# A change to a kernel

A Trainium2 kernel in raw Bass. Each change is traced through the code before it is run; then its result is given, and at the end why.

## The inputs

From the reference program:

~~~python
D_MODEL = 1024
BATCH = 1
SEQ = 512
DEPTH = 1
DEC_BATCH = 8
DEC_SEQ = 1
PAST_LEN = 4096
PAGE_SIZE = 128
D_CONV = D_MODEL
CONV_K = 31
GLA_HEADS = 4
GLA_DK = D_MODEL // 2
GLA_DV = D_MODEL
GLA_HK = GLA_DK // GLA_HEADS
GLA_HV = GLA_DV // GLA_HEADS
GLA_RANK = 16
GLA_TAU = 16.0
GLA_CHUNK = 64
D_FF = ((8 * D_MODEL // 3 + 255) // 256) * 256
N_ADA = 9
EPS = 1e-6
IN_SPLITS = (D_CONV, D_CONV, GLA_DK, GLA_DK, GLA_DV, GLA_DV, GLA_RANK, D_MODEL, D_MODEL)
N_IN = sum(IN_SPLITS)
kernel_name = 'hybrid_conformer_gla_decoder_step'
_drawn_inputs = setup_inputs
def setup_inputs(seed: int = 0) -> dict:
    key = jax.random.key(seed)
    ks = jax.random.split(key, 40)
    def nrm(k, shape, scale):
        return jax.random.normal(k, shape, dtype=jnp.float32) * scale
    def gain(k, shape):
        return 1.0 + nrm(k, shape, 0.02)
    L = DEPTH
    return {
        'x_prompt': nrm(ks[0], (BATCH, SEQ, D_MODEL), 1.0),
        'x_sample': nrm(ks[1], (DEC_BATCH, DEC_SEQ, D_MODEL), 1.0),
        'c_prompt': nrm(ks[2], (BATCH, D_MODEL), 1.0),
        'c_sample': nrm(ks[3], (DEC_BATCH, D_MODEL), 1.0),
        'state_conv': nrm(ks[4], (L, DEC_BATCH, CONV_K - 1, D_CONV), 0.5),
        'state_gla': nrm(ks[5], (L, DEC_BATCH, GLA_HEADS, GLA_HK, GLA_HV), 0.5),
        'w_ada': nrm(ks[6], (L, D_MODEL, N_ADA * D_MODEL), 0.5 * D_MODEL ** -0.5),
        'b_ada': nrm(ks[7], (L, N_ADA * D_MODEL), 0.01),
        'norm_ffn1': gain(ks[8], (L, D_MODEL)),
        'ffn1_gate': nrm(ks[9], (L, D_MODEL, D_FF), D_MODEL ** -0.5),
        'ffn1_up': nrm(ks[10], (L, D_MODEL, D_FF), D_MODEL ** -0.5),
        'ffn1_down': nrm(ks[11], (L, D_FF, D_MODEL), D_FF ** -0.5),
        'norm_mix': gain(ks[12], (L, D_MODEL)),
        'w_in': nrm(ks[13], (L, D_MODEL, N_IN), D_MODEL ** -0.5),
        'conv_w': nrm(ks[14], (L, CONV_K, D_CONV), CONV_K ** -0.5),
        'conv_b': nrm(ks[15], (L, D_CONV), 0.02),
        'conv_ln_g': gain(ks[16], (L, D_CONV)),
        'conv_ln_b': nrm(ks[17], (L, D_CONV), 0.02),
        'w_conv_out': nrm(ks[18], (L, D_CONV, D_MODEL), D_CONV ** -0.5),
        'w_alpha': nrm(ks[19], (L, GLA_RANK, GLA_DK), GLA_RANK ** -0.5),
        'b_alpha': nrm(ks[20], (L, GLA_DK), 0.1),
        'gla_norm': gain(ks[21], (L, GLA_DV)),
        'w_gla_out': nrm(ks[22], (L, GLA_DV, D_MODEL), GLA_DV ** -0.5),
        'w_out': nrm(ks[23], (L, D_MODEL, D_MODEL), D_MODEL ** -0.5),
        'norm_ffn2': gain(ks[24], (L, D_MODEL)),
        'ffn2_gate': nrm(ks[25], (L, D_MODEL, D_FF), D_MODEL ** -0.5),
        'ffn2_up': nrm(ks[26], (L, D_MODEL, D_FF), D_MODEL ** -0.5),
        'ffn2_down': nrm(ks[27], (L, D_FF, D_MODEL), D_FF ** -0.5),
        'norm_final': gain(ks[28], (D_MODEL,)),
        'w_ada_final': nrm(ks[29], (D_MODEL, 2 * D_MODEL), 0.5 * D_MODEL ** -0.5),
        'b_ada_final': nrm(ks[30], (2 * D_MODEL,), 0.01),
    }
def setup_inputs(seed=0):
    import zlib
    import numpy as np
    out = dict(_drawn_inputs(seed))
    spreads = {}
    factors = {'norm_ffn1': 8.0,
     'conv_b': 8.0,
     'conv_ln_g': 64.0,
     'conv_ln_b': 64.0,
     'gla_norm': 64.0,
     'norm_ffn2': 22.698,
     'norm_final': 7.582,
     'b_ada_final': 4.214}
    for name, (base, spread) in spreads.items():
        noise = np.random.default_rng([zlib.crc32(name.encode()), seed]).standard_normal(out[name].shape)
        drawn = base * np.exp(spread * noise) if base else spread * noise
        out[name] = __import__('jax').numpy.asarray(drawn.astype(out[name].dtype))
    for name, factor in factors.items():
        out[name] = (out[name] * factor).astype(out[name].dtype)
    return out
~~~

## The kernel

This version passes the check below. Parts that the changes do not touch are left out, as marked.

~~~python
from contextlib import ExitStack
import numpy as np
import concourse.bass as bass
from concourse import mybir
F32 = mybir.dt.float32
F32R = mybir.dt.float32r
BF16 = mybir.dt.bfloat16
U16 = mybir.dt.uint16
ALU = mybir.AluOpType
ACT = mybir.ActivationFunctionType
AX_X = mybir.AxisListType.X
P = 128
D = 1024
KT = D // P
NP = 512
NS = 8
N = NP + NS
HALF = N // 2
FF = 2816
TAPS = 31
# ... lines 21 to 32 left out
VECS = ["norm_ffn1", "norm_mix", "norm_ffn2", "norm_final", "conv_b", "conv_ln_g", "conv_ln_b",
        "gla_norm", "b_alpha"]
VROW = {name: 8 * j for j, name in enumerate(VECS)}
NVEC = 8 * 8 + 4
TAPS_AT = [1, 2, 1, 1, 2, 0, 1, 2, 1, 2, 2, 0]
# ... lines 38 to 47 stand in the diff
        self.base, self.per, self.i = base, per, i
    def __add__(self, k):
        return Lin(self.base + k, self.per, self.i)
    def half(self):
        return Lin(self.base // 2, self.per // 2, self.i)
    def value(self, mul=1, add=0):
        v = self.base * mul + add
        return v if self.i is None else self.i * (self.per * mul) + v
class Chain:
    def __init__(self, eng, sem):
        self.eng, self.sem, self.n = eng, sem, Lin(0)
# ... lines 59 to 68 left out
        self.eng.wait_ge(self.sem, self.n.value(add=-back))
# ... lines 70 to 75 left out
    with eng.Fori(0, count - peel) as i:
        yield i, peel
# ... lines 78 to 84 stand in the diff
    at, n = {}, 0
    for name, units in ([(f"{w}1_{g}", u) for g in range(3) for w, u in (("up", GROUPS[g] * 2), ("down", 8))]
                        + [("conv", 16), ("alr", 4), ("qk", 8), ("v", 8), ("gates", 24),
# ... lines 88 to 92 left out
def decoder_step(nc, a, o):
    at, UNITS = plan()
    A = {k: v for k, v in a.items()}
    with ExitStack() as ctx:
        def sb(name, shape, dt=F32):
            return ctx.enter_context(nc.sbuf_tensor(name, shape, dt))
        def overlay(*views):
            out = []
            for name, shape, dt in views[:-1]:
                with nc.sbuf_tensor(name, shape, dt) as t:
                    out.append(t)
            name, shape, dt = views[-1]
            out.append(sb(name, shape, dt))
            return out
        def sem(name):
            return ctx.enter_context(nc.semaphore(name))
# ... lines 109 to 137 left out
        SB = wk("SB").rearrange("p (c n) -> p c n", c=NC)
        ST = wk("ST").rearrange("p (b n) -> p b n", b=NS)
# ... lines 140 to 156 stand in the diff
        cw = sb("cw", [P, TAPS * KT])
# ... lines 158 to 167 stand in the diff
        walpha, alr = work[0:RANK, 0:HEADS * DK], work[0:RANK, HEADS * DK:HEADS * DK + N]
        x_rows = x[0:NS, 0:4, :].rearrange("p a n -> p (a n)")
        vs, km = x_rows[:, 0:D], x_rows[:, D:2 * D].rearrange("p (b n) -> p b n", b=NS)
        x_rows_d = nc.dram_tensor("x_rows_d", [NS, 4 * N], F32, kind="Internal").ap()
        ysrow = d[0:NS, 0:2, :].rearrange("p a n -> p (a n)")[:, 0:D]
        crow = rows[0:9, 0:D]
        xsrow = rows[0:NS, D:2 * D]
        vrow = rows[0:NVEC, 2 * D:2 * D + P]
        brow = rows[0:NADA, 2 * D + P:2 * D + 2 * P]
        cwrow = rows[0:TAPS * 4, 2 * D + 2 * P:2 * D + 4 * P].rearrange("p (g n) -> p g n", g=2)
        srow = convs[0:120, 0:2 * D].rearrange("p (g n) -> p g n", g=2)
        sT = convs[:, 2 * D:].rearrange("p (t b j) -> p t b j", t=KT, b=NS)
        def ada_slot(m):
            slot = m.base % 2
            loads = (m + (-ADA0 - slot)).half() + (ADA0 + 5) // 6 + 1
            return raw_a[:, slot], s_araw[slot], loads.value(16)
        def first_slot(i):
            slot = i % 6
            return raw_a[:, slot] if slot < 2 else raw_w[:, slot - 2], s_araw[slot], 16 * (i // 6 + 1)
        pu = [ctx.enter_context(nc.psum_tensor(f"pu{p}", [P, 2, 512], F32)) for p in range(2)]
        pg = ctx.enter_context(nc.psum_tensor("pg", [P, 4, 512], F32))
# ... lines 189 to 193 left out
        s_hi, s_lo, s_done = sem("w_hi_ready"), sem("w_lo_ready"), sem("unit_done")
        s_evac = [sem("even_unit_out_of_psum"), sem("odd_unit_out_of_psum")]
# ... lines 196 to 205 stand in the diff
        s_hf, s_hh, s_h = sem("h_full"), sem("h_hi_ready"), sem("h_split")
        s_ln = sem("conv_tiles_added")
# ... lines 208 to 245 left out
        def _(sp):
            def cols(w, c, k=KT, r0=0):
                v = w[r0:r0 + k * P, :].rearrange("(k p) n -> p k n", p=P)
                return v[:, :, bass.ds(c if isinstance(c, int) else sp.snap(c), 256)]
            def load(n, slot, src, k=KT):
                if n.i is not None or n.base >= 4:
                    sp.wait_ge(s_lo, n.value(add=-2))
                    sp.sem_inc(s_free, 1)
                sp.dma_start(raw[:, slot, 0:k, :], src).then_inc(s_raw[slot], 16)
            def pair(n, w, c, c2=None, k=KT, r0=0):
                load(n, 0, cols(w, c, k, r0), k)
                w2, c2 = c2 if c2 is not None else (w, c + 256)
                load(n + 2, 1, cols(w2, c2, k, r0), k)
            def ffn(which):
                wg, wu, wd = (A[f"ffn{which}_{w}"][0] for w in ("gate", "up", "down"))
                for g in range(3):
                    r0 = sum(GROUPS[:g]) * P
                    n0 = at[f"up{which}_{g}"]
                    for i, k in bodies(sp, GROUPS[g] // 2, n0 == 0):
                        c = r0 if i is None else i * 256 + (r0 + 256 * k)
# ... lines 266 to 271 stand in the diff
                pair(Lin(at["conv"], 4, i), w_in, i * 256 + W_IN["cb"], (w_in, i * 256 + W_IN["ca"]))
            pair(Lin(at["alr"]), w_in, W_IN["a"], (w_in, W_IN["a"]))
            for name, w, c in (("qk", w_in, W_IN["q"]), ("v", w_in, W_IN["v"])):
                with sp.Fori(0, 2) as i:
# ... lines 276 to 284 left out
            for a, b in ((0, 4), (4, 6), (6, 8)):
                sp.wait_ge(s_ye, b)
                sp.dma_start(yp[:, :, a * P:b * P], ytok[:, :, a * P:b * P]).then_inc(s_fin, 16)
            sp.wait_ge(s_yse, 1)
            sp.dma_start(o["y_sample"].rearrange("b t d -> (b t) d"), ysrow).then_inc(s_fin, 16)
            sp.wait_ge(s_fin, 64)
# ... lines 291 to 298 stand in the diff
            def first_load(i):
                if i >= 6:
                    pool.wait_ge(s_ad, i - 5)
                dst, s_loaded, _ = first_slot(i)
                v = w_ada.rearrange("(k p) n -> p k n", p=P)
                pool.dma_start(dst, v[:, :, FIRST[i] * 256:FIRST[i] * 256 + 256]).then_inc(s_loaded, 16)
            nc.gpsimd.memset(ident[:], 0.0).then_inc(s_const, 1)
            nc.gpsimd.memset(ones[:], 1.0).then_inc(s_const, 1)
            pool.wait_ge(s_const, 1)
            nc.gpsimd.affine_select(out=ident[:], in_=ident[:], compare_op=ALU.not_equal, fill=1.0,
# ... lines 309 to 318 stand in the diff
            nc.gpsimd.memset(masks[:], 0.0).then_inc(s_const, 1)
            n = CONSTS_SMALL + 1
            pool.wait_ge(s_const, n)
            for l, h in enumerate(LEVELS):
                v = masks[:, l, :].rearrange("p (b e t) -> p b e t", e=2, t=h)
                nc.gpsimd.memset(v[:, :, 1, :], 1.0).then_inc(s_const, 1)
                n += 1
                for base, step in ((0, 1), (h - 1, -1)):
                    pool.wait_ge(s_const, n)
                    nc.gpsimd.affine_select(out=v, in_=v, compare_op=ALU.is_ge, fill=0.0, base=base,
                                            pattern=[[-step * 2 * h, P // (2 * h)], [0, 2], [0, h]],
                                            channel_multiplier=step).then_inc(s_const, 1)
                    n += 1
            nc.gpsimd.affine_select(out=masks[:, 7, :], in_=masks[:, 7, :], compare_op=ALU.not_equal,
# ... lines 333 to 339 stand in the diff
            with pool.Fori(0, 4) as i:
                for j in range(2):
                    ada_load(Lin(36 + j, 2, i), A["w_ada_final"], i * 512 + 256 * j)
            pool.dma_start(o["conv_s"][0, :, 0:TAPS - 2, :], A["state_conv"][0, :, 1:TAPS - 1, :]
                           ).then_inc(s_cpy, 16)
            pool.wait_ge(s_te, 5)
            pool.wait_ge(s_tp, 3 + KT)
            rows_st = A["state_conv"][0].rearrange("(g b) j f -> g (b j) f", g=2)
            for g in range(2):
                pool.dma_start(convs[0:120, g * D:(g + 1) * D], rows_st[g]).then_inc(s_ld["st"], 16)
            st_in = A["state_gla"][0].rearrange("b h k v -> h k b v")
            st_out = o["gla_s"][0].rearrange("b h k v -> h k b v")
            pool.wait_ge(s_done, at["conv"])
            pool.dma_start(walpha, A["w_alpha"][0]).then_inc(s_ld["wa"], 16)
# ... lines 354 to 357 left out
            pool.dma_start(o["conv_p"][0, 0], flat(sg[:])[0:TAPS - 1, 0:D]).then_inc(s_cst, 16)
# ... lines 359 to 383 left out
        def _(pe):
            mm = nc.tensor.matmul
            def weights_and_psum(n, p):
                pe.wait_ge(s_lo, n.value(add=1))
                if n.i is not None or n.base >= 2:
                    pe.wait_ge(s_evac[p], n.half().value())
            def unit(n, p, hi, lo, k_tiles=KT, ready=None, done=1):
                weights_and_psum(n, p)
                for k in range(k_tiles):
# ... lines 393 to 398 left out
                    for j, (w, m) in enumerate(((w_hi, hi), (w_hi, lo), (w_lo, hi))):
                        for e in range(2):
                            last = mm(pu[p][:, e, 0:HALF], w[p][:, k, :], m[:, k, e * HALF:(e + 1) * HALF],
                                      start=(k == 0 and j == 0), stop=(k == k_tiles - 1 and j == 2))
                last.then_inc(s_done, done)
            def unit_pair(n, hi, lo, s, v, between=None):
                for p in range(2):
                    weights_and_psum(n + p, p)
                for k in range(KT):
                    pe.wait_ge(s, v + k + 1)
                    if k == 1 and between is not None:
                        between()
                    for p in range(2):
                        for j, (w, m) in enumerate(((w_hi, hi), (w_hi, lo), (w_lo, hi))):
                            for e in range(2):
                                last = mm(pu[p][:, e, 0:HALF], w[p][:, k, :], m[:, k, e * HALF:(e + 1) * HALF],
                                          start=(k == 0 and j == 0), stop=(k == KT - 1 and j == 2))
                        if k == KT - 1:
# ... lines 417 to 429 stand in the diff
                    pe.wait_ge(s_mod, m.value(add=-1))
                pe.wait_ge(s_ar, m.value(1, 1))
# ... lines 432 to 443 left out
                pe.wait_ge(s_sq, KT * (q + 1))
                sums(sg[:, 1, :], ps, start=False).then_inc(s_ss, 1)
# ... lines 446 to 486 stand in the diff
                    pe.wait_ge(s_td if t % 2 else s_te, (2 + t // 2 - 2) if t % 2 == 0 else t // 2 - 1)
                for c in range(4):
                    last = nc.tensor.transpose(pu[t % 4 // 2][:, t % 2, c * P:(c + 1) * P],
                                               xtok[:, c, t * P:(t + 1) * P], ident[:])
                last.then_inc(s_tp, 1)
            pe.wait_ge(s_ld["xs"], 16)
            for t in range(KT):
                last = nc.tensor.transpose(pg[:, 0, NS * t:NS * t + NS], xsrow[:, t * P:(t + 1) * P], ident[0:NS, 0:NS])
            last.then_inc(s_tp, 1)
            pe.wait_ge(s_ld["vec"], 16 * len(VECS))
            pe.wait_ge(s_ld["b"], 32)
            pe.wait_ge(s_ld["cw"], 32)
            nc.tensor.transpose(pg[:, 1, 0:NVEC], vrow, ident[0:NVEC, 0:NVEC])
            nc.tensor.transpose(pg[:, 1, NVEC:NVEC + NADA], brow, ident[0:NADA, 0:NADA])
            for g in range(2):
# ... lines 502 to 507 stand in the diff
            first_transpose(0)
            first_ada(2)
            first_transpose(1)
            pe.wait_ge(s_te, 5)
            norm_sums(0, pu[1])
            for i in range(3, ADA0):
                first_ada(i)
                first_transpose(i - 1)
            def rest():
                first_transpose(ADA0 - 1)
                pe.wait_ge(s_const, CONSTS)
            def ffn(which):
                def ada_part(c, m, i):
                    if which == 1:
                        (ada_transpose if c % 2 else ada)(Lin(m + c // 2, 2, i))
                for g in range(3):
                    n0 = at[f"up{which}_{g}"]
# ... lines 525 to 542 left out
            def state_transposes(t0):
                pe.wait_ge(s_ld["st"], 32)
# ... lines 545 to 731 left out
        def _(act):
            af = nc.scalar.activation
            chain = Chain(act, s_ac)
            def split_hi(n, p, slot):
                act.wait_ge(s_raw[slot], n.half().half().value(16, 16))
                nc.scalar.copy(w_hi[p][:], raw[:, slot, :, p * P:(p + 1) * P]).then_inc(s_hi, 1)
            def step(n, more=True):
                act.wait_ge(s_done, n.value(1, 1))
# ... lines 740 to 772 stand in the diff
                if t.i is not None or t.base >= 2:
                    act.wait_ge(s_sqf, t.value(add=KT * q - 1))
                if s is not None:
                    act.wait_ge(s, t.value(add=v + 1))
                af(sg[:, t.base % 2, :], tile(src, t.value()), ACT.Square).then_inc(s_sq, 1)
# ... lines 778 to 783 left out
            def modulate(j, sc, sh, tiles=range(KT)):
                for t in tiles:
                    act.wait_ge(s_xn, KT * j + t + 1)
                    full = sg[:, t % 2, 0:NP]
                    af(full, full, ACT.Identity, bias=mod[:, 8 * sh + t, 0:1], scale=mod[:, 8 * sc + t, 0:1]
                       ).then_inc(s_hf, 1)
                    act.wait_ge(s_hf, KT * j + t + 1)
                    nc.scalar.copy(h_hi[:, t, 0:NP], full).then_inc(s_hh, 1)
            act.dma_start(crow[0:1, :], A["c_prompt"]).then_inc(s_ld["c"], 16)
            act.dma_start(crow[1:9, :], A["c_sample"]).then_inc(s_ld["c"], 16)
# ... lines 794 to 851 stand in the diff
                    for i, k0 in bodies(act, GROUPS[g] // 2, n0 == 0):
                        for c in range(4):
                            n = Lin(n0 + 4 * k0 + c, 4, i)
# ... lines 855 to 859 left out
                            else:
                                act.wait_ge(s_evac[c % 2], n.half().value(1, 1))
# ... lines 862 to 864 left out
                    n0 = at[f"down{which}_{g}"]
# ... lines 866 to 881 left out
            def conv_units(i, n0, per):
                for c in range(4):
                    n = Lin(n0 + c, per, i)
                    step(n)
                    if c < 2:
                        if i is not None:
                            act.wait_ge(s_evac[c], n.half().value())
# ... lines 889 to 899 left out
            act.wait_ge(s_done, n + 1)
            for e in (1, 0):
                nc.scalar.copy(alr[:, e * HALF:(e + 1) * HALF], pu[0][0:RANK, e, 0:HALF]).then_inc(s_evac[e], 2)
            for c in range(2):
                act.wait_ge(s_raw[1], Lin(n).half().half().value(16, 16))
# ... lines 905 to 1013 left out
            def o_roots(h):
# ... lines 1015 to 1019 left out
                af(lb[:, h:h + 2, :], lb[:, h:h + 2, :], ACT.Exp, scale=-0.5).then_inc(s_om, 1)
            o_roots(0)
            for i, k in bodies(act, 2, 1):
# ... lines 1023 to 1026 left out
                for c in range(4):
# ... lines 1028 to 1033 left out
                    nc.scalar.copy(tile(o_hi, t.value()), tile(qk, t.value())).then_inc(s_oh, 1)
            with act.Fori(0, 2) as i:
                for c in range(4):
                    step(Lin(at["ygla"] + c, 4, i))
                    act.wait_ge(s_mf, i * 4 + (c + 1))
                    nc.scalar.copy(tile(h_hi, i * 4 + c), sg[:, c % 2, :]).then_inc(s_mh, 1)
# ... lines 1040 to 1052 left out
            nc.scalar.copy(ysrow.rearrange("p (e n) -> p e n", e=2), pu[0][0:NS, :, :]).then_inc(s_yse, 1)
        @block.vector
        def _(dve):
# ... lines 1056 to 1058 left out
            def split_lo(n, p, slot):
                dve.wait_ge(s_raw[slot], n.half().half().value(16, 16))
                dve.wait_ge(s_hi, n.value(1, 1))
                V.tensor_tensor(w_lo[p][:], raw[:, slot, :, p * P:(p + 1) * P], w_hi[p][:].bitcast(F32),
                                ALU.subtract).then_inc(s_lo, 1)
            def step(n, more=True):
                dve.wait_ge(s_done, n.value(1, 1))
                if more:
                    c = n.base % 4
                    split_lo(n + 2, c % 2, ((c + 2) // 2) % 2)
            def psum(p):
                return pu[p][:, :, 0:HALF]
            def part(j):
# ... lines 1072 to 1086 stand in the diff
                bias = vt[:, NVEC + 2 * m:NVEC + 2 * m + 2].unsqueeze(2).to_broadcast([P, 2, 10])
                V.tensor_tensor(mod[:, 2 * m:2 * m + 2, :], pg[:, i % 2, 0:20].rearrange("p (t c) -> p t c", t=2),
# ... lines 1089 to 1106 left out
            def add_square(q, t):
                dve.wait_ge(s_sq, t.value(add=KT * q + 1))
                if t.i is None and t.base == 0:
                    V.tensor_copy(sg[:, 2, :], sg[:, 0, :]).then_inc(s_sqf, 1)
                else:
                    dve.wait_ge(s_sqf, t.value(add=KT * q))
                    V.tensor_tensor(sg[:, 2, :], sg[:, 2, :], sg[:, t.base % 2, :], ALU.add).then_inc(s_sqf, 1)
            def last_square(q):
                dve.wait_ge(s_sqf, KT * (q + 1) - 1)
                dve.sem_inc(s_sqf, 1)
# ... lines 1117 to 1130 left out
            def first_tiles(t):
                for k in (t, t + 1):
                    if k >= 2:
                        dve.wait_ge(s_h, k - 1)
                    V.tensor_tensor(sg[:, k % 2, 0:NP], x[:, k, 0:NP], sg[:, 3, 0:NP], ALU.mult).then_inc(s_xn, 1)
                two = slice(t, t + 2)
                rs = sg[:, 3, NP:N].unsqueeze(1).to_broadcast([P, 2, NS])
                chain.link(V.tensor_tensor(hs[:, two, :], x[:, two, NP:N], rs, ALU.mult))
                chain.link(V.tensor_tensor(hs[:, two, :], hs[:, two, :], part(SC1)[:, two, 1:9], ALU.mult))
                chain.link(V.tensor_tensor(hs[:, two, :], hs[:, two, :], part(SH1)[:, two, 1:9], ALU.add))
                chain.link(V.tensor_copy(h_hi[:, two, NP:N], hs[:, two, :]))
                V.tensor_tensor(h_lo[:, two, NP:N], hs[:, two, :], h_hi[:, two, NP:N].bitcast(F32), ALU.subtract)
                for k in (t, t + 1):
                    dve.wait_ge(s_hh, k + 1)
                    V.tensor_tensor(h_lo[:, k, 0:NP], sg[:, k % 2, 0:NP], h_hi[:, k, 0:NP].bitcast(F32),
                                    ALU.subtract).then_inc(s_h, 1)
            def modulate(j, sc, sh, final=False):
                rstd(j + 1)
                dve.wait_ge(s_rstd, j + 1)
                def samples():
                    rs = sg[:, 3, NP:N].unsqueeze(1).to_broadcast([P, KT, NS])
                    chain.link(V.tensor_tensor(hs[:], x[:, :, NP:N], rs, ALU.mult))
                    chain.link(V.tensor_tensor(hs[:], hs[:], part(sc)[:, :, 1:9], ALU.mult))
                    if final:
                        V.tensor_tensor(x[:, :, NP:N], hs[:], part(sh)[:, :, 1:9], ALU.add).then_inc(s_ys, 1)
                    else:
                        chain.link(V.tensor_tensor(hs[:], hs[:], part(sh)[:, :, 1:9], ALU.add))
                        chain.link(V.tensor_copy(h_hi[:, :, NP:N], hs[:]))
                        V.tensor_tensor(h_lo[:, :, NP:N], hs[:], h_hi[:, :, NP:N].bitcast(F32), ALU.subtract)
                def normed(t):
                    if final and t >= 2:
                        dve.wait_ge(s_yn, t - 1)
                    if not final and t >= 2:
                        dve.wait_ge(s_h, KT * j + t - 1)
                    V.tensor_tensor(sg[:, t % 2, 0:NP], x[:, t, 0:NP], sg[:, 3, 0:NP], ALU.mult).then_inc(s_xn, 1)
                def staged(t):
                    dve.wait_ge(s_yt, t + 2)
                    V.tensor_copy(ytok[:, :, t * P:(t + 1) * P], pg[:, t % 4, :].rearrange("p (c n) -> p c n", c=4)
                                  ).then_inc(s_ye, 1)
                normed(0)
                for t in range(KT):
                    if t + 1 < KT:
                        normed(t + 1)
                    if t == 0:
                        samples()
                    if final:
                        staged(t)
                    if not final:
                        dve.wait_ge(s_hh, KT * j + t + 1)
                        V.tensor_tensor(h_lo[:, t, 0:NP], sg[:, t % 2, 0:NP], h_hi[:, t, 0:NP].bitcast(F32),
                                        ALU.subtract).then_inc(s_h, 1)
            def residual(n, m, gt):
                p = n.base % 2
                g = lambda a, b: flat(mod[:, bass.ds(m + 8 * gt, 1), a:b])
                ps = pu[p]
                V.scalar_tensor_tensor(tile(x, m, 0, HALF), ps[:, 0, 0:HALF], g(0, 1), tile(x, m, 0, HALF),
                                       ALU.mult, ALU.add)
                V.scalar_tensor_tensor(tile(x, m, HALF, NP), ps[:, 1, 0:NP - HALF], g(0, 1), tile(x, m, HALF, NP),
                                       ALU.mult, ALU.add)
# ... lines 1190 to 1199 stand in the diff
            dve.wait_ge(s_tp, 2 + KT)
            V.tensor_copy(x[:, :, NP:N], pg[:, 0, 0:KT * NS].rearrange("p (t n) -> p t n", n=NS)).then_inc(s_td, 1)
            dve.wait_ge(s_tp, 3 + KT)
            chain.link(V.tensor_copy(vt[:], pg[:, 1, 0:NVEC + NADA]))
            V.tensor_copy(cw[:], pg[:, 1, 160:160 + TAPS * KT]).then_inc(s_td, 1)
            gains = vt[:, 0:VROW["norm_final"] + KT]
# ... lines 1206 to 1212 stand in the diff
            for t in range(4, KT - 1):
# ... lines 1214 to 1226 stand in the diff
            split_lo(Lin(0), 0, 0)
            split_lo(Lin(1), 1, 0)
            first_tiles(2)
            first_out(6)
# ... lines 1231 to 1244 stand in the diff
                    a1 = a0 + sum(GROUPS[:g])
                    for i, k0 in bodies(dve, GROUPS[g] // 2, n0 == 0):
                        for c in range(4):
                            n = Lin(n0 + 4 * k0 + c, 4, i)
                            step(n)
                            if c >= 2:
                                p = c % 2
                                s = sg[:, p, :]
                                dve.wait_ge(s_evac[p], (n + (-2)).half().value(1, 1))
# ... lines 1254 to 1256 left out
                                V.tensor_tensor(tile(f_lo, t.value()), s, tile(f_hi, t.value()).bitcast(F32),
                                                ALU.subtract).then_inc(s_a, 1)
                            ada_part(c, ADA_UP[g] + 2 * k0, i)
                    if g == 0:
                        gate_of(gt)
# ... lines 1262 to 1274 stand in the diff
                                n = Lin(n0 + c, 4, i)
                                step(n)
                                residual(n, i * 4 + c, gt)
# ... lines 1278 to 1297 left out
            def conv_units(i, n0, per, t0, taps=False):
                for c in range(4):
                    n = Lin(n0 + c, per, i)
                    step(n)
                    if c >= 2:
                        p = c % 2
                        dve.wait_ge(s_evac[p], (n + (-2)).half().value(1, 1))
# ... lines 1305 to 1317 left out
            for c in range(2):
                dve.wait_ge(s_raw[1], Lin(n).half().half().value(16, 16))
                dve.wait_ge(s_hi, n + 3 + c)
                dve.sem_inc(s_lo, 1)
# ... lines 1322 to 1412 left out
            with dve.Fori(0, 2) as i:
                conv.loop(i, 46)
                chain.loop(i, 5)
                for hh in range(2):
                    h = Lin(hh, 2, i)
                    for s in range(6):
# ... lines 1419 to 1482 left out
                        done, more = sum(TAPS_AT[:c]), sum(TAPS_AT[:c + 1])
# ... lines 1484 to 1515 left out
            for t in range(KT):
# ... lines 1517 to 1519 left out
                V.tensor_tensor(h_lo[:, t, :], d[:, t, :], h_hi[:, t, :].bitcast(F32), ALU.subtract).then_inc(s_h, 1)
            def o_rstd(h):
# ... lines 1522 to 1524 left out
                refine(lb[:, h, :], pg[:, 2 * (h % 2):2 * (h % 2) + 2, 0:HALF], DV).then_inc(s_or, 1)
            def yconv_unit(t):
                step(t + at["yconv"])
                m = halves(tile(work_t, t.value(add=KT)))
                V.scalar_tensor_tensor(m, m, 1.0, psum(t.base % 2), ALU.add, ALU.mult).then_inc(s_evac[t.base % 2], 1)
# ... lines 1530 to 1534 left out
            for i, k in bodies(dve, 2, 1):
# ... lines 1536 to 1542 left out
                for c in range(4):
# ... lines 1544 to 1549 left out
                    V.tensor_tensor(ot, ot, tile(lb, Lin(2 * k + c // 2, 2, i).value()), ALU.mult).then_inc(s_ox, 1)
# ... lines 1551 to 1557 left out
            with dve.Fori(0, 2) as i:
                for c in range(4):
# ... lines 1560 to 1565 left out
                    dve.wait_ge(s_evac[c % 2], n.half().value(1, 1))
                    V.tensor_tensor(s, s, tile(work_t, t + KT), ALU.add).then_inc(s_mf, 1)
                    dve.wait_ge(s_mh, i * 4 + (c + 1))
                    V.tensor_tensor(tile(h_lo, t), s, tile(h_hi, t).bitcast(F32), ALU.subtract).then_inc(s_mp, 1)
            dve.wait_ge(s_xr, 16)
# ... lines 1571 to 1581 stand in the diff
            scale_of(SCF, "norm_final")
            modulate(4, SCF, SHF, final=True)
_INS = ["x_prompt", "x_sample", "c_prompt", "c_sample", "state_conv", "state_gla", "w_ada", "b_ada", "norm_ffn1",
# ... lines 1585 to 1599 left out
~~~

## The check

Each version is built for the chip and then run in the instruction-level simulator with its race detector on. The run must end, and the outputs must be finite and agree with the reference within bounds. A version can fail by a data race, a semaphore race, a deadlock, NaN or inf, wrong values, a read of memory that it has not written, or a refusal by the build. The simulator fills memory that was never written with NaN and refuses most reads of bytes that still belong to an earlier tile. The race detector takes semaphore waits and drains, with what follows from them, as order. Queue order serves between TensorE's matmuls and transposes, except in the row-tile case below; on another engine it does not order a compute instruction's write after an earlier compute instruction's read, whatever the distance. It also counts as data races, when nothing orders them, two engines on one PSUM bank and 32-partition quadrant, reads included; two matmuls from different row tiles of one tiling mode into one bank and quadrant; and two Pool instructions in which different Q7 cores both read or both write the same 16 partitions, the cores being counted from each operand's start partition. A wait on an engine's compute instruction covers its earlier compute instructions. Most reads of SBUF or PSUM bytes last written under another tensor's name are refused, padding included.

## Change 1, to the kernel above

~~~diff
--- before.py
+++ after.py
@@ -38,10 +38,11 @@
 TAPS2_AT = [0, 0, 1, 1, 1, 2, 0, 0, 1, 1, 1, 0]
 HIDDEN0 = 2
 LN_EXP, SILU, SIGMOID, EXP_TANH = "natural_log_exp_and_others", "silu_and_others", "sigmoid_and_others", "exp_and_others"
-CONSTS = 30
+CONSTS = 32
 CONSTS_START = 3
-CONSTS_SMALL = 7
+CONSTS_SMALL = 9
 NADA = 88
+CG = 32
 (SH1, SC1, GT1, SH2, SC2, GT2, SH3, SC3, GT3, SHF, SCF) = range(11)
 class Lin:
     def __init__(self, base, per=0, i=None):
@@ -78,7 +79,6 @@
 ADA0 = 8
 ADA_SLABS = NADA // 2
 FIRST = [4, 0, 5, 1, 6, 2, 7, 3]
-SPLIT_AT = [2, 4, 5, 6]
 ADA_UP = [ADA0, ADA0 + GROUPS[0] + 4, ADA0 + GROUPS[0] + GROUPS[1] + 8]
 ADA_DOWN = [ADA_UP[g] + GROUPS[g] for g in range(3)]
 def plan():
@@ -140,17 +140,15 @@
         raw_w = work[:, 0:4 * KT * 256].rearrange("p (s k n) -> p s k n", s=4, k=KT)
         work_t = work[:].rearrange("p (t n) -> p t n", t=2 * KT)
         t_gg, t_gc = work_t[:, 0:KT, :], work_t[:, KT:, :]
-        wa0, qk = overlay(("wa0", [P, 2, KT, 256], F32R), ("qk", [P, KT, N], F32))
+        qk = sb("qk", [P, KT, N])
         xtok, convs, vtok, ytok, o_lo = overlay(
             ("xtok", [P, 4, D], F32), ("convs", [P, 2 * D + KT * NS * TAPS], F32),
             ("vtok", [P, NC, D], F32), ("ytok", [P, 4, D], F32), ("o_lo", [P, KT, N], F32R))
-        rows, wa1, o_hi, u = overlay(("rows", [P, 2 * D + 4 * P], F32), ("wa1", [P, 2, KT, 256], F32R),
-                                ("o_hi", [P, KT, N], F32R),
+        rows, o_hi, u = overlay(("rows", [P, 2 * D + 4 * P], F32), ("o_hi", [P, KT, N], F32R),
                                 ("u", [P, KT, UP], F32))
         raw_a, d = overlay(("raw_a", [P, 2, KT, 256], F32), ("d", [P, KT, N], F32))
         lb = sb("lb", [P, HEADS, N])
-        wa = [wa0, wa1]
-        rows_a = lb[0:20, 0:2, 0:256]
+        rows_a = lb[:, 0:2, 0:256]
         sg = sb("sg", [P, 4, N])
         mod = sb("mod", [P, NADA, 10])
         vt = sb("vt", [P, NVEC + NADA])
@@ -158,10 +156,9 @@
         masks = sb("masks", [P, len(LEVELS) + 1, P], BF16)
         ident = sb("ident", [P, P])
         ones = sb("ones", [P, P])
-        sel = sb("sel", [20, 10])
+        sel = sb("sel", [P, 10])
         eps = sb("eps", [P, 1])
-        c_f = sb("c_f", [P, KT, 10])
-        c_hl = sb("c_hl", [P, KT, 20], F32R)
+        c_f = sb("c_f", [P, KT, CG])
         t8 = sb("t8", [P, 2, NS])
         hs = sb("hs", [P, KT, NS])
         ks8 = sb("ks8", [NS, DK])
@@ -196,10 +193,9 @@
         s_const = sem("consts_ready")
         s_ld = {k: sem("loaded_" + k) for k in ("x", "c", "xs", "vec", "b", "cw", "st", "wa")}
         s_tp, s_te, s_td = sem("start_transposed"), sem("start_read_by_act"), sem("start_read_by_dve")
-        s_cf, s_c = sem("c_ready"), sem("c_split")
+        s_cf = sem("c_cleared")
         s_araw = [sem(f"ada_raw{j}_loaded") for j in range(6)]
-        s_afree = sem("ada_slabs_found_free")
-        s_wah, s_wal, s_ad = sem("ada_hi_ready"), sem("ada_lo_ready"), sem("ada_rows_in_psum")
+        s_ad = sem("ada_rows_in_psum")
         s_ar, s_at, s_mod = sem("ada_rows_ready"), sem("ada_rows_transposed"), sem("modulation_ready")
         s_sq, s_sqf, s_ss = sem("square_ready"), sem("square_added"), sem("sums_in_psum")
         s_root, s_rstd, s_xn = sem("root_ready"), sem("rstd_ready"), sem("x_times_rstd")
@@ -266,6 +262,17 @@
                         pair(Lin(n0 + 4 * k, 4, i), wg, c, (wu, c))
                     with sp.Fori(0, 2) as i:
                         pair(Lin(at[f"down{which}_{g}"], 4, i), wd, i * 512, k=GROUPS[g], r0=r0)
+            sp.dma_start(xsrow, A["x_sample"].rearrange("b t d -> (b t) d")).then_inc(s_ld["xs"], 16)
+            for name in VECS:
+                v = A[name] if name == "norm_final" else A[name][0]
+                r = v.shape[0] // P
+                sp.dma_start(vrow[VROW[name]:VROW[name] + r, :], v.rearrange("(r n) -> r n", n=P)
+                             ).then_inc(s_ld["vec"], 16)
+            sp.dma_start(brow[0:72, :], A["b_ada"][0].rearrange("(r n) -> r n", n=P)).then_inc(s_ld["b"], 16)
+            sp.dma_start(brow[72:88, :], A["b_ada_final"].rearrange("(r n) -> r n", n=P)).then_inc(s_ld["b"], 16)
+            cwr = A["conv_w"][0].rearrange("j (t n) -> (j t) n", n=P)
+            for g in range(2):
+                sp.dma_start(cwrow[:, g, :], cwr[g * 124:(g + 1) * 124, :]).then_inc(s_ld["cw"], 16)
             sp.wait_ge(s_araw[4], 16)
             ffn(1)
             with sp.Fori(0, 4) as i:
@@ -291,8 +298,7 @@
         @block.gpsimd
         def _(pool):
             def ada_load(m, w, c):
-                pool.wait_ge(s_wal, m.value(add=-5))
-                pool.sem_inc(s_afree, 1)
+                pool.wait_ge(s_ad, m.value(add=-1))
                 dst, s_loaded, _ = ada_slot(m)
                 v = w.rearrange("(k p) n -> p k n", p=P)
                 pool.dma_start(dst, v[:, :, bass.ds(c, 256)]).then_inc(s_loaded, 16)
@@ -309,10 +315,10 @@
                                     base=0, pattern=[[-1, P]], channel_multiplier=1).then_inc(s_const, 1)
             first_load(0)
             nc.gpsimd.memset(sel[:], 0.0).then_inc(s_const, 1)
-            for j in range(2):
+            for j in range(4):
                 pool.wait_ge(s_const, CONSTS_START + 1 + j)
                 nc.gpsimd.affine_select(out=sel[:], in_=sel[:], compare_op=ALU.not_equal, fill=1.0,
-                                        base=-10 * j, pattern=[[-1, 10]], channel_multiplier=1).then_inc(s_const, 1)
+                                        base=-CG * j, pattern=[[-1, 10]], channel_multiplier=1).then_inc(s_const, 1)
             nc.gpsimd.memset(eps[:], EPS).then_inc(s_const, 1)
             for i in range(1, 8):
                 first_load(i)
@@ -333,7 +339,6 @@
                                     fill=1.0, base=0, pattern=[[-1, P]], channel_multiplier=1
                                     ).then_inc(s_const, 1)
             assert n + 1 == CONSTS
-            pool.wait_ge(s_ad, ADA0)
             with pool.Fori(0, (36 - ADA0) // 2) as i:
                 for j in range(2):
                     ada_load(Lin(ADA0 + j, 2, i), w_ada, i * 512 + 256 * (ADA0 + j))
@@ -417,13 +422,16 @@
                             last.then_inc(s_done, 1)
             def ada(m):
                 slot = m.base % 2
+                src, s_loaded, v = ada_slot(m)
                 pe.wait_ge(s_ar, m.value(add=-1))
-                pe.wait_ge(s_wal, m.value(1, -3))
+                pe.wait_ge(s_loaded, v)
+                ada_rows_of(src, slot).then_inc(s_ad, 1)
+            def ada_rows_of(src, slot):
                 for k in range(KT):
-                    for j in range(2):
-                        last = mm(pg[0:20, 2 + slot, 0:256], c_hl[:, k, :], wa[slot][:, j, k, :],
-                                  start=(k == 0 and j == 0), stop=(k == KT - 1 and j == 1))
-                last.then_inc(s_ad, 1)
+                    g = k % 4
+                    last = mm(pg[CG * g:CG * (g + 1), 2 + slot, 0:256], c_f[:, k, :], src[:, k, :],
+                              start=(k < 4), stop=(k >= 4), tile_position=(0, CG * g))
+                return last
             def ada_transpose(m):
                 slot = m.base % 2
                 if m.i is not None or m.base >= 2:
@@ -446,41 +454,24 @@
             def first_ada(i):
                 if i >= 2:
                     pe.wait_ge(s_ar, i - 1)
-                rows_ps = pg[:, 2 + i % 2, 0:256]
-                if i in SPLIT_AT:
-                    j = SPLIT_AT.index(i)
-                    pe.wait_ge(s_c, 2)
-                    pe.wait_ge(s_wal, j + 1)
-                    for k in range(KT):
-                        for e in range(2):
-                            last = mm(rows_ps[0:20], c_hl[:, k, :], wa[j % 2][:, e, k, :],
-                                      start=(k == 0 and e == 0), stop=(k == KT - 1 and e == 1))
-                else:
-                    src, s_loaded, v = first_slot(i)
-                    pe.wait_ge(s_te, 1)
-                    pe.wait_ge(s_loaded, v)
-                    for k in range(KT):
-                        last = mm(rows_ps[0:10], c_f[:, k, :], src[:, k, :], start=(k == 0), stop=(k == KT - 1))
-                last.then_inc(s_ad, 1)
+                src, s_loaded, v = first_slot(i)
+                pe.wait_ge(s_te, 1)
+                pe.wait_ge(s_loaded, v)
+                ada_rows_of(src, i % 2).then_inc(s_ad, 1)
             def first_transpose(i):
                 slot = i % 2
                 pe.wait_ge(s_ar, i + 1)
                 if i >= 2:
                     pe.wait_ge(s_mod, i - 1)
                 for e in range(2):
-                    half = slice(e * P, (e + 1) * P)
-                    if i in SPLIT_AT:
-                        last = mm(pg[:, slot, 10 * e:10 * e + 10], rows_a[:, slot, half], sel[:], start=True, stop=True)
-                    else:
-                        last = nc.tensor.transpose(pg[:, slot, 10 * e:10 * e + 10], rows_a[0:10, slot, half],
-                                                   ident[0:10, 0:10])
+                    last = mm(pg[:, slot, 10 * e:10 * e + 10], rows_a[:, slot, e * P:(e + 1) * P], sel[:],
+                              start=True, stop=True)
                 last.then_inc(s_at, 1)
             pe.wait_ge(s_const, CONSTS_START)
             pe.wait_ge(s_ld["c"], 32)
             for t in range(KT):
                 last = nc.tensor.transpose(pg[:, 0, 10 * t:10 * t + 9], crow[:, t * P:(t + 1) * P], ident[0:9, 0:9])
             last.then_inc(s_tp, 1)
-            first_ada(0)
             pe.wait_ge(s_ld["x"], 64)
             for t in range(KT):
                 if t >= 4:
@@ -502,6 +493,7 @@
                 last = nc.tensor.transpose(pg[:, 1, 160 + g * 124:160 + g * 124 + 124], cwrow[:, g, :],
                                            ident[0:124, 0:124])
             last.then_inc(s_tp, 1)
+            first_ada(0)
             first_ada(1)
             pe.wait_ge(s_const, CONSTS_SMALL)
             pe.wait_ge(s_td, 6)
@@ -740,33 +732,18 @@
                 if more:
                     c = n.base % 4
                     split_hi(n + 2, c % 2, ((c + 2) // 2) % 2)
-            def ada_split(m):
-                act.wait_ge(s_ad, m.value(add=-1))
-                src, s_loaded, v = ada_slot(m)
-                act.wait_ge(s_loaded, v)
-                nc.scalar.copy(wa[m.base % 2][:, 0], src).then_inc(s_wah, 1)
-            def first_split(j):
-                i = SPLIT_AT[j]
-                if j == 1:
-                    act.wait_ge(s_tp, 3 + KT)
-                if j >= 2:
-                    act.wait_ge(s_ad, SPLIT_AT[j - 2] + 1)
-                src, s_loaded, v = first_slot(i)
-                act.wait_ge(s_loaded, v)
-                nc.scalar.copy(wa[j % 2][:, 0], src).then_inc(s_wah, 1)
             def first_rows(i):
                 slot = i % 2
-                r = 20 if i in SPLIT_AT else 10
                 if i >= 2:
                     act.wait_ge(s_at, i - 1)
                 act.wait_ge(s_ad, i + 1)
-                nc.scalar.copy(rows_a[0:r, slot], pg[0:r, 2 + slot, 0:256]).then_inc(s_ar, 1)
+                nc.scalar.copy(rows_a[:, slot], pg[:, 2 + slot, 0:256]).then_inc(s_ar, 1)
             def ada_rows(m):
                 slot = m.base % 2
                 if m.i is not None or m.base >= 2:
                     act.wait_ge(s_at, m.value(add=-1))
                 act.wait_ge(s_ad, m.value(1, 1))
-                nc.scalar.copy(rows_a[:, slot], pg[0:20, 2 + slot, 0:256]).then_inc(s_ar, 1)
+                nc.scalar.copy(rows_a[:, slot], pg[:, 2 + slot, 0:256]).then_inc(s_ar, 1)
             def psum(p):
                 return pu[p][:, :, 0:HALF]
             def square(q, t, src, s=None, v=0):
@@ -794,58 +771,38 @@
             xp = A["x_prompt"][0].rearrange("(c p) d -> c p d", p=P)
             for c in range(4):
                 act.dma_start(xtok[:, c, :], xp[c]).then_inc(s_ld["x"], 16)
-            act.dma_start(xsrow, A["x_sample"].rearrange("b t d -> (b t) d")).then_inc(s_ld["xs"], 16)
-            for name in VECS:
-                v = A[name] if name == "norm_final" else A[name][0]
-                r = v.shape[0] // P
-                act.dma_start(vrow[VROW[name]:VROW[name] + r, :], v.rearrange("(r n) -> r n", n=P)
-                              ).then_inc(s_ld["vec"], 16)
-            act.dma_start(brow[0:72, :], A["b_ada"][0].rearrange("(r n) -> r n", n=P)).then_inc(s_ld["b"], 16)
-            act.dma_start(brow[72:88, :], A["b_ada_final"].rearrange("(r n) -> r n", n=P)).then_inc(s_ld["b"], 16)
-            cwr = A["conv_w"][0].rearrange("j (t n) -> (j t) n", n=P)
-            for g in range(2):
-                act.dma_start(cwrow[:, g, :], cwr[g * 124:(g + 1) * 124, :]).then_inc(s_ld["cw"], 16)
             act.wait_ge(s_cf, 1)
             act.wait_ge(s_tp, 1)
             af(c_f[:, :, 0:9], pg[:, 0, 0:80].rearrange("p (t n) -> p t n", n=10)[:, :, 0:9], ACT.Silu
                ).then_inc(s_te, 1)
-            act.wait_ge(s_te, 1)
-            nc.scalar.copy(c_hl[:, :, 0:10], c_f[:]).then_inc(s_c, 1)
             act.preload_act_table_set(LN_EXP)
             for t in range(0, KT, 2):
                 act.wait_ge(s_tp, 2 + t)
                 nc.scalar.copy(x[:, t, 0:NP], pu[t % 4 // 2][:, 0, :]).then_inc(s_te, 1)
-            first_split(0)
-            first_rows(0)
             act.wait_ge(s_te, 5)
             act.wait_ge(s_td, 5)
             for t in range(0, 4):
                 square(0, Lin(t), x)
-            first_rows(1)
+            first_rows(0)
             for t in range(4, KT):
                 square(0, Lin(t), x)
-            first_split(1)
+            first_rows(1)
             first_rows(2)
             rstd(1, SILU, pu[1])
             first_rows(3)
-            first_split(2)
+            modulate(0, SC1, SH1, range(0, 2))
             first_rows(4)
-            first_split(3)
             first_rows(5)
-            modulate(0, SC1, SH1, range(0, 2))
+            modulate(0, SC1, SH1, range(2, 4))
             first_rows(6)
             split_hi(Lin(0), 0, 0)
+            first_rows(7)
             split_hi(Lin(1), 1, 0)
-            modulate(0, SC1, SH1, range(2, 4))
-            first_rows(7)
             modulate(0, SC1, SH1, range(4, KT))
-            for m in range(ADA0, ADA0 + 2):
-                ada_split(Lin(m))
             def ffn(which):
                 def ada_part(c, m, i):
                     if which == 1 and c % 2 == 0:
                         ada_rows(Lin(m + c // 2, 2, i))
-                        ada_split(Lin(m + c // 2 + 2, 2, i))
                 for g in range(3):
                     n0 = at[f"up{which}_{g}"]
                     a0 = (which - 1) * (FF // P) + sum(GROUPS[:g])
@@ -1072,15 +1029,6 @@
                 return mod[:, 8 * j:8 * j + 8, :]
             def vec(r):
                 return vt[:, r:r + KT].unsqueeze(2).to_broadcast([P, KT, 10])
-            def ada_split(m):
-                slot = m.base % 2
-                dve.wait_ge(s_wah, m.value(1, -3))
-                V.tensor_tensor(wa[slot][:, 1], ada_slot(m)[0], wa[slot][:, 0].bitcast(F32), ALU.subtract
-                                ).then_inc(s_wal, 1)
-            def first_split(j):
-                dve.wait_ge(s_wah, j + 1)
-                V.tensor_tensor(wa[j % 2][:, 1], first_slot(SPLIT_AT[j])[0], wa[j % 2][:, 0].bitcast(F32), ALU.subtract
-                                ).then_inc(s_wal, 1)
             def first_out(i):
                 m = FIRST[i]
                 dve.wait_ge(s_at, i + 1)
@@ -1190,10 +1138,13 @@
                 V.tensor_tensor(t8[:, p, :], ps[:, 1, NP - HALF:HALF], g(1, 9), ALU.mult).then_inc(s_evac[p], 1)
                 dve.wait_ge(s_evac[p], n.half().value(1, 1))
                 V.tensor_tensor(tile(x, m, NP, N), tile(x, m, NP, N), t8[:, p, :], ALU.add).then_inc(s_x, 1)
+            def last_residual(n, m, gt, more=True):
+                dve.wait_ge(s_done, n.value(1, 1))
+                residual(n, m, gt)
+                if more:
+                    step(n)
             V.memset(c_f[:], 0.0).then_inc(s_cf, 1)
             V.memset(t8[:], 0.0).then_inc(s_a, HIDDEN0)
-            dve.wait_ge(s_c, 1)
-            V.tensor_tensor(c_hl[:, :, 10:20], c_f[:], c_hl[:, :, 0:10].bitcast(F32), ALU.subtract).then_inc(s_c, 1)
             for t in range(1, KT, 2):
                 dve.wait_ge(s_tp, 2 + t)
                 V.tensor_copy(x[:, t, 0:NP], pu[t % 4 // 2][:, 1, :]).then_inc(s_td, 1)
@@ -1206,7 +1157,6 @@
             chain.link(V.tensor_scalar(gains, gains, -0.5 / D, None, ALU.mult))
             gains = vt[:, VROW["conv_ln_g"]:VROW["conv_ln_g"] + KT]
             chain.link(V.tensor_scalar(gains, gains, -0.5 / D, None, ALU.mult))
-            first_split(0)
             for t in range(4):
                 add_square(0, Lin(t))
             first_out(0)
@@ -1214,13 +1164,10 @@
                 add_square(0, Lin(t))
             last_square(0)
             first_out(1)
-            first_split(1)
             rstd(1, pu[1])
             dve.wait_ge(s_rstd, 1)
             first_out(2)
-            first_split(2)
             first_out(3)
-            first_split(3)
             first_tiles(0)
             first_out(4)
             first_out(5)
@@ -1231,14 +1178,10 @@
             first_tiles(4)
             first_out(7)
             first_tiles(6)
-            for m in range(ADA0, ADA0 + 2):
-                ada_split(Lin(m))
             def ffn(which, gt):
                 def ada_part(c, m, i):
                     if which == 1 and c % 2:
                         ada_out(Lin(m + c // 2, 2, i))
-                    elif which == 1:
-                        ada_split(Lin(m + c // 2 + 2, 2, i))
                 a0 = (which - 1) * (FF // P)
                 for g in range(3):
                     n0 = at[f"up{which}_{g}"]
@@ -1262,13 +1205,16 @@
                     n0 = at[f"down{which}_{g}"]
                     if g == 2:
                         q = (1, 4)[which - 1]
-                        for c in range(8):
+                        for c in range(KT - 1):
                             step(Lin(n0 + c), n0 + c + 2 < UNITS)
                             residual(Lin(n0 + c), c, gt)
                             if c:
                                 add_square(q, Lin(c - 1))
                             ada_part(c, ADA_DOWN[g], None)
+                        add_square(q, Lin(KT - 2))
                         last_square(q)
+                        last_residual(Lin(n0 + KT - 1), KT - 1, gt, n0 + KT + 1 < UNITS)
+                        ada_part(KT - 1, ADA_DOWN[g], None)
                     else:
                         with dve.Fori(0, 2) as i:
                             for c in range(4):
@@ -1571,11 +1517,15 @@
             for i, k in bodies(dve, 2, 1):
                 for c in range(4):
                     n = Lin(at["out"] + 4 * k + c, 4, i)
+                    if c == 3 and i is not None:
+                        add_square(3, Lin(KT - 2))
+                        last_square(3)
+                        last_residual(n, Lin(4 * k + c, 4, i).value(), GT2)
+                        continue
                     step(n)
                     residual(n, Lin(4 * k + c, 4, i).value(), GT2)
                     if i is not None or c:
                         add_square(3, Lin(4 * k + c - 1, 4, i))
-            last_square(3)
             scale_of(SC3, "norm_ffn2")
             modulate(3, SC3, SH3)
             ffn(2, GT3)
~~~

### Trace

1. The hunks in order.
 - Constants: `CONSTS` 32, `CONSTS_SMALL` 9, `CG = 32`; `SPLIT_AT` goes.
 - SBUF: `wa0` and `wa1` leave the overlays; `rows_a` widens to 128 partitions of `lb`; `sel` becomes `[P, 10]`, `c_f` `[P, KT, 32]`; `c_hl` goes.
 - Semaphores: `s_c`, `s_afree`, `s_wah`, `s_wal` go.
 - SP takes over the loads of `xsrow`, `vrow`, `brow`, `cwrow`.
 - Pool: `ada_load` waits on `s_ad`; `sel` gets four selects; `wait_ge(s_ad, ADA0)` goes.
 - PE: `ada_rows_of` runs fp32 matmuls in four column tiles into `pg` banks 2 and 3; `first_transpose` always uses `sel`; `first_ada(0)` moves later.
 - ACT: the splits go; `first_rows`, `modulate` and `split_hi` are reordered.
 - DVE: the splits go; `last_residual` is added; the tails of `ffn` and the `out` loop change.

2. Constants. `s_const` counts memset ident, memset ones and the select (3), memset `sel` (4), four selects (8), memset `eps` (9). That equals `CONSTS_SMALL = 9`. Select j waits for `3 + 1 + j`, so each sees its predecessor complete. Two more selects give 30 + 2 = 32, so `assert n + 1 == CONSTS` holds.

3. Is `sel` the right reduction? The fill falls where p - 32j - col = 0, for j = 0..3 and col = 0..9. `rows_a` as the stationary operand gives sums over p of rows times `sel`, so the four partial sums add up. Partitions 32g+10..32g+31 meet zeros in `sel`, and hold finite values because `V.memset(c_f[:], 0.0)` covers all 32 columns. `af(c_f[:, :, 0:9], ...)` waits on `s_cf`, and PE waits on `s_te` 1. Closed.

4. Column tiles. For k = 0..3, g = k and `start=True`; for k = 4..7, g = k - 4, `start=False`, `stop=True`. The Trainium skill's PSUM page says that `first_mm` clears the bank only on the quadrants written, so the start of g = 1 leaves g = 0's bits alone. The row tile is 0 throughout, and output start partitions 0/32/64/96 match the column positions. An output of 256 fp32 is 1 KiB, inside a bank. No fault is found here.

5. Space. `c_f` is 8·32·4 = 1024 bytes against 320 + 640 for `c_f` and `c_hl`; growth is 64 bytes. `sel` stays at 40 bytes per partition, since fewer partitions still reserve all 128. The overlays do not grow.

6. Slab slots. `first_load(6)` waits for `s_ad >= 1`, so slab 0's reader of slot 0 is done. `ada_load(8)` waits for `s_ad >= 7`, meaning i = 6, the last reader of slot 0, is done. m = 9 waits for 8, and m = 20 waits for 19, meaning slab 18 is done. `ada_slot(8)` expects 16·(0 + 2 + 1) = 48 on `s_araw[0]`, after loads 0, 6 and 8. Does an early increment fill the count? No: the next load is issued only after PE has passed the former wait. `raw_a` now has PE as its late reader, while `d` overlays it; where the last two slabs are consumed is left out.

7. Moved SP loads. They target disjoint slices of fresh `rows`; PE waits for `xs` 16, `vec` 16·9, `b` 32 and `cw` 32 as before. Moving `first_ada(0)` removes a `s_te >= 1` wait in front of the x transposes. Does the xs transpose into `pg` bank 0 then race with the Silu read? At t = 4 PE waits for `s_te >= 2 + 2 - 2 = 2`, which requires Silu's increment. Closed.

8. Startup, first part. ACT runs squares 0-3, `first_rows(0)`, squares 4-7, `first_rows(1)`, `first_rows(2)`, `rstd`, `first_rows(3)`.
 - PE's `first_ada(2)` needs `s_ar >= 1`, given by `first_rows(0)`; `first_transpose(0)` follows.
 - DVE's `first_out(0)` then goes, and `add_square(4)` onward releases square 6, which needs `s_sqf >= 5`.
 - `first_transpose(1)` needs `s_ar >= 2` after square 7; square 7 needs `s_sqf >= 6`, from `add_square(5)`. No cycle here.
 - `modulate(0, SC1, SH1, range(0, 2))` waits for `s_xn >= 1` and 2, from `first_tiles(0)`. In front of that DVE has `first_out(2)` and `first_out(3)`, which need `s_at >= 4`; PE's `first_transpose(3)` needs `s_ar >= 4` (`first_rows(3)`, already done) and `s_mod >= 2`. No cycle here either.
 - `first_rows(4)` needs `s_at >= 3` and `s_ad >= 5`; `first_rows(5)` needs `s_at >= 4` and `s_ad >= 6`. PE reaches `first_ada(5)` with `s_ar >= 4`. Both pass, so `s_ar` = 6.

9. Startup, second part: does the new place of `modulate(0, SC1, SH1, range(2, 4))`, straight after `first_rows(5)`, agree with DVE's order?
 - ACT now runs `first_rows(5)`, `modulate(... range(2, 4))`, `first_rows(6)`, `split_hi(Lin(0), 0, 0)`, `first_rows(7)`, `split_hi(Lin(1), 1, 0)`.
 - At j = 0, t = 2, `act.wait_ge(s_xn, KT * j + t + 1)` waits for `s_xn >= 3`.
 - DVE's order is `first_tiles(0)`, `first_out(4)`, `first_out(5)`, `split_lo(Lin(0), 0, 0)`, `split_lo(Lin(1), 1, 0)`, `first_tiles(2)`. The hunk ends at old line 1226 with `first_out(5)`, and lines 1227 to 1229 are printed and unchanged.
 - `first_tiles(0)` gives `s_xn` = 2 (k = 0, 1). The third increment is the first `V.tensor_tensor` of `first_tiles(2)`.

10. What does DVE need before it reaches that? `split_lo(Lin(0), 0, 0)` does `dve.wait_ge(s_hi, n.value(1, 1))`, that is `s_hi >= 1`. The printed source of `s_hi` is `split_hi` on ACT: `nc.scalar.copy(w_hi[p][:], ...).then_inc(s_hi, 1)`. Its first call is `split_hi(Lin(0), 0, 0)`, behind the blocked modulate. Could an earlier ACT instruction supply it? The startup sequence from `act.wait_ge(s_cf, 1)` to that call is printed in the diff, and contains no other `split_hi`. Other `s_xn` increments come from DVE's own later instructions.

11. So ACT waits for `s_xn` 3 from DVE, and DVE waits for `s_hi` 1 from ACT. Each engine holds its own instructions in order behind the wait, so neither can run ahead. In the version before, both `split_hi` calls preceded `modulate(... range(2, 4))`, which matched DVE's two `split_lo` calls before `first_tiles(2)`. Even with the first call supplied, `split_lo(Lin(1))` needs `s_hi >= 2`, and the second call also stands behind the modulate. PE stops soon after: `first_transpose(6)` waits for `s_ar >= 7`, from `first_rows(6)`, also behind the modulate.

12. Remaining places. `last_residual` waits for `s_done`, runs the residual, then `step(n)` repeats a satisfied wait and does the later split; its order differs, but no wait in it looks back at itself. `add_square(q, Lin(KT - 2))` then `last_square(q)` leaves `s_sqf` at KT·(q+1) as before. None of this is reached.

13. Weighing. The arithmetic, the slot reuse and the column tiles hold on the printed lines. The circular wait between ACT and DVE during startup depends on no timing and occurs on every schedule. A refusal of the column-tiled fp32 matmul by the build is the lesser possibility. The forecast is a deadlock, with ACT at `s_xn >= 3` and DVE at `s_hi >= 1`.

Verdict before the run: it deadlocks (chance of passing: 3 in 100).

### Result

The version deadlocked.

~~~text
DeadlockException: Deadlock detected!
simulate(): machine quiescent with 10 timeline(s) still parked — deadlock:
  Core 0: DVE waits for ACT, ACT waits for DVE.
  The program has branches, so an instruction said to be still to come may never run.
  Core 0: DVE is stuck at I-9626 (TensorTensor, kernel.py:1019): w_hi_ready (Sem103) is 0 and must be >= 1. ACT I-7874 (TensorCopy, kernel.py:729) would add 1, but comes 6 instructions after I-7863, where ACT is stuck; 115 more instructions would add to it.
  Core 0: ACT is stuck at I-7863 (Activation, kernel.py:765): x_times_rstd (Sem136) is 2 and must be >= 3. DVE I-9631 (TensorTensor, kernel.py:1083) would add 1, but comes 3 instructions after I-9626, where DVE is stuck; 37 more instructions would add to it.
  Core 0: PL is stuck at I-14784 (FusedRegOps, just before kernel.py:304): ada_rows_in_psum (Sem127) is 8 and must be >= 9. PE I-1121 (Matmult, kernel.py:432) would add 1, but comes 111 instructions after I-998, where PE is stuck; 15 more instructions would add to it.
  Core 0: PE is stuck at I-998 (EventSemaphore, just before kernel.py:467): ada_rows_ready (Sem128) is 6 and m
~~~

## Trying a fix

Steps 9 to 11 found this fault: ACT I-7863 needs `x_times_rstd` 3 but it is 2, and DVE I-9626 needs `w_hi_ready` 1 but it is 0. The moved `modulate(0, SC1, SH1, range(2, 4))` must follow both `split_hi` calls, matching DVE's unchanged order.

~~~diff
--- before.py
+++ after.py
@@ -794,9 +794,9 @@
             first_rows(4)
             first_rows(5)
-            modulate(0, SC1, SH1, range(2, 4))
             first_rows(6)
             split_hi(Lin(0), 0, 0)
             first_rows(7)
             split_hi(Lin(1), 1, 0)
+            modulate(0, SC1, SH1, range(2, 4))
             modulate(0, SC1, SH1, range(4, KT))
             def ffn(which):
~~~

ACT now supplies `s_hi` 1 and 2 before it asks for `s_xn` 3, so DVE reaches `first_tiles(2)`. `first_rows(7)` needs `s_ad` 8 and `s_at` 6, which PE reaches with `s_ar` 6 and `s_mod` 4, before either modulate. No count or space total moves. The remaining risk is a second fault behind the startup, in the `last_residual` tails or the overlay of `raw_a` by `d`; a pass is still the likelier outcome. Chance of passing: 87 in 100.

The patched version passed the check.

The pass confirms that ACT and DVE now clear the startup in matching order; the patched version was not run on a chip. The patch cures the fault and adds no wait. It gives up the early place of `modulate(0, SC1, SH1, range(2, 4))` ahead of `first_rows(6)`. By the printed waits, moving DVE's `first_tiles(2)` ahead of its two `split_lo` calls instead would also break this cycle; that was not run.

## Why change 1 failed

The deciding rule comes from the code: each engine meets its own waits in program order, and these two orders close a cycle. Before the change, both `split_hi` calls stood ahead of the modulate of tiles 2 and 3, which protected the waits. A chip would hang too, since the Trainium skill's page on hangs lists unsatisfiable semaphore waits as a cause; not run.

The trace in hindsight. Steps 9 to 11 decided it.

Step 8 is false in "`first_transpose(0)` follows": the printed order is `first_transpose(0)`, `first_ada(2)`, `first_transpose(1)`. Both of the first two need `s_ar >= 1` from `first_rows(0)`, so its finding of no cycle stands.

The doubt in step 13 about a refusal of the column-tiled fp32 matmul is settled: the failing version was built, since the simulator ran it until the deadlock. The patched version passed with `ada_rows_of`, `sel`, the moved SP loads and `last_residual` as the change wrote them, so steps 2 to 7 and 12 met no fault in the check. Step 6 left the late readers of `raw_a` open because their lines are left out; the pass shows no race there.

To carry over. When a change reorders calls on one engine, list the partner engine's calls in their order, and check that no wait now stands ahead of the increment which the partner needs before it can supply that wait.
